# A change to a kernel

A Trainium2 kernel in Tile. Each change is traced through the code before it is run; then its result is given, and at the end why.

## The inputs

From the reference program:

~~~python
D_MODEL = 1024
BATCH = 1
SEQ = 512
DEPTH = 1
DEC_BATCH = 1
DEC_SEQ = 512
PAST_LEN = 128
N_MEM = 256
EPS = 1e-6
S5_WIDTH = D_MODEL // 2
S5_GROUP = 16
S5_GROUPS = S5_WIDTH // S5_GROUP
S5_STATE = 64
DIFF_HEADS = 4
DIFF_DH = D_MODEL // 16
DIFF_VDH = 2 * DIFF_DH
DIFF_QK_WIDTH = 2 * DIFF_HEADS * DIFF_DH
DIFF_WIDTH = DIFF_HEADS * DIFF_VDH
X_HEADS = 4
X_DH = D_MODEL // 8
X_WIDTH = X_HEADS * X_DH
BRANCH_WIDTH = D_MODEL // 2
N_BRANCH = 3
D_FF = -(-8 * D_MODEL // (3 * 256)) * 256
ROPE_THETA = 500000.0
ROPE_DIM = DIFF_DH // 4
Q_BLOCK = 128
IN_SPLITS = (S5_WIDTH,
             S5_WIDTH + DIFF_QK_WIDTH,
             S5_WIDTH + 2 * DIFF_QK_WIDTH,
             S5_WIDTH + 2 * DIFF_QK_WIDTH + DIFF_WIDTH,
             S5_WIDTH + 2 * DIFF_QK_WIDTH + DIFF_WIDTH + X_WIDTH)
IN_COLS = IN_SPLITS[-1] + N_BRANCH * D_MODEL
kernel_name = 'hybrid_s5_diffattn_memory_encoder'
~~~

The reference program's inputs, by name, type and shape:

~~~text
x_prompt: float32 [1, 512, 1024]
x_sample: float32 [1, 512, 1024]
mem_prompt: float32 [1, 256, 1024]
mem_sample: float32 [1, 256, 1024]
norm_mix: float32 [1, 1024]
norm_mem: float32 [1, 1024]
w_in: float32 [1, 1024, 5632]
s5_lambda_re: float32 [1, 2, 32, 64]
s5_lambda_im: float32 [1, 2, 32, 64]
s5_log_step: float32 [1, 2, 32]
s5_b_re: float32 [1, 2, 32, 64, 16]
s5_b_im: float32 [1, 2, 32, 64, 16]
s5_c_re: float32 [1, 2, 32, 16, 64]
s5_c_im: float32 [1, 2, 32, 16, 64]
s5_d: float32 [1, 512]
s5_w_glu: float32 [1, 512, 512]
s5_b_glu: float32 [1, 512]
diff_lambda_q1: float32 [1, 64]
diff_lambda_k1: float32 [1, 64]
diff_lambda_q2: float32 [1, 64]
diff_lambda_k2: float32 [1, 64]
diff_subln: float32 [1, 128]
w_mem_kv: float32 [1, 1024, 1024]
w_up: float32 [1, 3, 512, 1024]
w_out: float32 [1, 1024, 1024]
norm_ffn: float32 [1, 1024]
w_ffn_in: float32 [1, 1024, 5632]
w_ffn_out: float32 [1, 2816, 1024]
norm_final: float32 [1024]
~~~

## The kernel

This version passes the check below. Parts that the changes do not touch are left out, as marked.

~~~python
import math
from contextlib import ExitStack, contextmanager
import numpy as np
import concourse.bass as bass
import concourse.tile as tile
from concourse import mybir
from concourse._compat import with_exitstack
F32 = mybir.dt.float32
F32R = mybir.dt.float32r
I32 = mybir.dt.int32
AF = mybir.ActivationFunctionType
ALU = mybir.AluOpType
AX = mybir.AxisListType
PSUM = bass.MemoryType.PSUM
DRAM = bass.MemoryType.DRAM
P = 128
L = 512
DM = 1024
KD = DM // P
NS = 2
NT = NS * L
EPS = 1e-6
NMEM = 256
FF = 2816
KFF = FF // P
T = 8
NC = L // T
G = 32
VISITS = ((0, 0, 2), (1, 0, 3), (2, 0, 3), (3, 0, 4), (0, 2, 5), (1, 3, 6), (2, 3, 6), (3, 4, 7), (0, 5, 9), (1, 6, 9),
          (2, 6, 9), (3, 7, 9))
NPAIR = 9
NPREP = (16, 28)
NG = (7, 6, 3)
NWARM = 10
SCAN = (33, 40, 47, 53, 60)
ROUND = 12582912.0
# ... lines 37 to 39 left out
    def __init__(self, tc, eng):
        self.tc, self.eng, self.on = tc, eng, False
    def put(self, ins):
        if self.on:
            self.tc.keep_in_program_order(ins)
        return ins
    def matmul(self, *args, **kw):
        return self.put(self.eng.matmul(*args, **kw))
    def transpose(self, *args, **kw):
        return self.put(self.eng.transpose(*args, **kw))
@with_exitstack
def encoder(ctx: ExitStack, tc: tile.TileContext, a, out):
    nc = tc.nc
    V, S, PO, PE = nc.vector, nc.scalar, nc.gpsimd, InOrder(tc, nc.tensor)
    cst = ctx.enter_context(tc.tile_pool(name="cst", bufs=1))
    edge = ctx.enter_context(tc.tile_pool(name="edge", bufs=1, side="right"))
    pad_r = edge.tile([P, 248], F32, name="pad_r")
    V.memset(pad_r, 0.0)
    wp = ctx.enter_context(tc.tile_pool(name="wp", bufs=2))
    rp = ctx.enter_context(tc.tile_pool(name="rp", bufs=2))
    V.memset(rp.tile([P, 184], F32, name="pad_c", bufs=1), 0.0)
    pools = {}
    def open_tags(es, side=None, **tags):
        for tag, n in tags.items():
            pools[tag] = es.enter_context(tc.tile_pool(name=tag, bufs=n, side=side, reuse_waits="tile"))
    def open_banks(**tags):
        bank_es.close()
        for tag, n in tags.items():
            pools[tag] = bank_es.enter_context(tc.tile_pool(name=tag, bufs=n, space=PSUM, reuse_waits="tile"))
# ... lines 69 to 72 left out
    drp = ctx.enter_context(tc.tile_pool(name="drp", bufs=1, space=DRAM))
    def slot(tag, shape=(P, NT), dt=F32, name="sl"):
        return pools[tag].tile(list(shape), dt, tag=tag, name=name)
    def bank(tag="mm"):
        return pools[tag].tile([P, 512], F32, tag=tag, name="bk" + tag)
    def aux():
        return bank("tr")
    ident = cst.tile([P, P], F32, name="ident")
    vec = cst.tile([P, N_VEC], F32, name="vec")
    nc.scalar.dma_start(vec, a["vecs"])
    onec = cst.tile([P, 2], F32, name="onec")
    V.memset(onec, 1.0)
    V.memset(cst.tile([P, 8], F32, name="pad_l"), 0.0)
    epsc = cst.tile([P, 1], F32, name="epsc")
    S.activation(out=epsc, in_=onec[:, 0:1], func=AF.Sqrt)
    S.activation(out=epsc, in_=onec[:, 0:1], func=AF.Copy, scale=EPS)
    def vcol(name, i=0):
        o = VEC[name][0] + i
        return vec[:, o : o + 1]
    def split(hi, lo, src, scale=None):
        if scale is None:
            h = S.copy(hi, src)
            l_ = V.tensor_tensor(out=lo, in0=src, in1=hi.bitcast(F32), op=ALU.subtract)
        else:
            h = S.activation(out=hi, in_=src, func=AF.Copy, scale=scale)
            l_ = V.scalar_tensor_tensor(out=lo, in0=src, scalar=scale, in1=hi.bitcast(F32), op0=ALU.mult, op1=ALU.subtract)
        return h, l_
    last_w = last_s = None
    def weight(src, n=DM, tag=None):
        nonlocal last_w, last_s
        wf = wp.tile([P, DM], F32, tag="wf", name="wf")
        last_w = nc.sync.dma_start(wf[:, :n], src)
        wh, wl = (slot(tag, dt=F32R, name=n_) if tag else wp.tile([P, DM], F32R, tag=n_, name=n_) for n_ in ("wh", "wl"))
        last_s = split(wh[:, :n], wl[:, :n], wf[:, :n])
        return wh, wl
    last_mm = None
    def mm3(outs, wh, wl, xs, k, nk):
        nonlocal last_mm
        ws = slice(k * P, (k + 1) * P)
        for s, (xh, xl) in enumerate(xs):
            PE.matmul(outs[s], wh[:, ws], xh, start=(k == 0), stop=False)
            PE.matmul(outs[s], wh[:, ws], xl, start=False, stop=False)
        for s, (xh, xl) in enumerate(xs):
            last_mm = PE.matmul(outs[s], wl[:, ws], xh, start=False, stop=(k == nk - 1))
    def proj(src, hi, lo, nk=KD, seqs=(0, 1)):
        wh, wl = weight(src, nk * P)
        outs = []
        for s in seqs:
            cs = slice(s * L, (s + 1) * L)
            outs.append(bank())
            for k in range(nk):
                mm3(outs[-1:], wh, wl, [(hi[k][:, cs], lo[k][:, cs])], k, nk)
        return outs
    def sum_sq(acc, x_, first, n=L, eng=PO):
        if first:
            S.square(acc[:, :n], x_)
        else:
            sq = rp.tile([P, L], F32, tag="nsq", name="nsq", bufs=2)
            S.square(sq[:, :n], x_)
            eng.tensor_tensor(out=acc[:, :n], in0=acc[:, :n], in1=sq[:, :n], op=ALU.add)
    def new_acc():
        return rp.tile([P, L], F32, tag="acc", name="acc", bufs=2)
    def rstd(acc, n, nt=4):
        ss = aux()
        for t in range(nt):
            PE.matmul(ss[:, t : t + 1], acc[:, t * P : (t + 1) * P], onec[:, 0:1], start=(t == 0), stop=(t == nt - 1))
        return factor(ss, n, nt)
    def factor(ss, n, nt=4, bias=epsc):
        rs = rp.tile([P, 4], F32, tag="rs", name="rs", bufs=4)
        S.activation(out=rs[:, :nt], in_=ss[:, :nt], func=AF.Sqrt, scale=1.0 / n, bias=bias)
        V.reciprocal(rs[:, :nt], rs[:, :nt])
        bc = aux()
        for t in range(nt):
            PE.transpose(bc[:, t * P : (t + 1) * P], rs[:, t : t + 1].broadcast_to([P, P]), ident)
        return rs, bc
    open_banks(mm=4, tr=4)
    bD = drp.tile([3, 4, P, NT], F32, name="bD")
    gD = drp.tile([24, P, NT], F32, name="gD")
    mD = drp.tile([4, P, 2, L], F32, name="mD")
    yD = drp.tile([512, T, NS, NC], F32, name="yD")
    uD = drp.tile([512, T, NS, NC], F32, name="uD")
# ... lines 154 to 161 left out
    def mem_part(i):
        mt_ = slot("ld", [P, 2, L], name="mt")
        for j in range(2):
            nc.sync.dma_start(mt_[:, j], a["memT"][:, 2 * i + j, :])
            split(mh[i][:, j, :], ml[i][:, j, :], mt_[:, j, :], scale=vcol("norm_mem", 2 * i + j))
    last_sq = None
    def sums(src, tag="wb", ss=None, ts=range(4)):
        nonlocal last_sq
        if ss is None:
            ss = rp.tile([P, 4], F32, tag="ss", name="ss", bufs=3)
        for t in ts:
            tk = slot(tag, [P, DM], name="tk")
            nc.sync.dma_start(tk, src[t])
            last_sq = S.activation(out=tk, in_=tk, func=AF.Square, accum_out=ss[:, t : t + 1])
        return ss
    xt = [slot("su", [P, KD, L], name="xt0"), [slot("wb", [P, 2, L], name="xt1") for _ in range(4)]]
    xt = [[xt[0][:, k] for k in range(KD)], [xt[1][k // 2][:, k % 2] for k in range(KD)], xt[0], xt[1]]
    def x_load(s, ts=range(4)):
        for i in ts:
            nc.sync.dma_start(xt[2][:, 2 * i : 2 * i + 2] if s == 0 else xt[3][i], a["xT"][s, :, 2 * i : 2 * i + 2, :])
    def x_norm(s, bc, ks):
        cs = slice(s * L, (s + 1) * L)
        for k in ks:
            x_ = xt[s][k]
            V.scalar_tensor_tensor(out=x_, in0=x_, scalar=vcol("norm_mix", k), in1=bc, op0=ALU.mult, op1=ALU.mult)
            S.copy(xh[k][:, cs], x_)
            V.tensor_tensor(out=xl[k][:, cs], in0=x_, in1=xh[k].bitcast(F32)[:, cs], op=ALU.subtract)
# ... lines 189 to 208 left out
    def mem_v(c, w):
        wh, wl = w
        if c == 0:
            ob.extend(bank() for _ in range(4))
        for im in [(i,) for i in range(4)] if c == 3 else [range(4)]:
            for n, (x_, w_) in enumerate(((mhk, wh), (mlk, wh), (mhk, wl))):
                for kt in (2 * c, 2 * c + 1):
                    wsl = slice((kt % 2) * L, (kt % 2) * L + L)
                    for i in im:
                        PE.matmul(ob[i], x_[kt][:, i * P : (i + 1) * P], w_[:, wsl], start=(kt == 0 and n == 0),
                                  stop=(kt == KD - 1 and n == 2))
    def queued():
        return tc.issue_after(last_w.ins)
    @contextmanager
    def yielding(sp):
        with tc.issue_after(sp[0].ins), tc.issue_after(sp[1].ins):
            yield
# ... lines 226 to 228 left out
    wf = wp.tile([P, DM], F32, tag="wf", name="wf")
    wh, wl = (wp.tile([P, DM], F32R, tag=n_, name=n_) for n_ in ("wh", "wl"))
# ... lines 231 to 249 left out
    norm = []
    mem_k(2, mw[2], lambda: norm.append(factor(ss0, DM)[1]))
    mw.append(weight(a["w_mv"][0]))
    with queued():
# ... lines 254 to 295 left out
    def x_of(k, s):
        return xh[k][:, s * L : (s + 1) * L], xl[k][:, s * L : (s + 1) * L]
# ... lines 298 to 310 left out
    def behind():
        return tc.issue_after(last_mm.ins)
    def gates(n):
        for _ in range(n):
            t = next(todo)
            o = proj(a["w_in"][20 + t], xh, xl)
            gt = slot("ld", name="gt")
            for s in range(NS):
                cs = slice(s * L, (s + 1) * L)
                S.activation(out=gt[:, cs], in_=o[s], func=AF.Tanh, scale=0.5)
            nc.sync.dma_start(gD[t], gt)
    next(s5)
# ... lines 323 to 336 left out
    rpp = res_.enter_context(tc.tile_pool(name="rope", bufs=1, side="right", reuse_waits="tile"))
    rope = []
    for nm in ("c", "s"):
        r_ = rpp.tile([P, L], F32, tag=f"r{nm}", name=f"r{nm}")
# ... lines 341 to 344 left out
    wD = {(m, p): drp.tile([P, n, 2, P], F32, name=f"wD{m}_{p}") for m, p, n in pieces if n}
    def raw_in(raw, m, p, whole=True):
        f = slice(2 * p * P, (2 * p + 2) * P)
        nc.sync.dma_start(raw[:, 1:3], a["w_fo"][m, :, f].rearrange("p (a n) -> p a n", n=P))
        if whole:
            return nc.sync.dma_start(raw[:, 0::3], a["w_fo"][m + 4, :, f].rearrange("p (a n) -> p a n", n=P))
        f = slice((2 * p + 1) * P, (2 * p + 2) * P)
        return nc.sync.dma_start(raw[:, 3], a["w_fo"][m + 4, :, f])
    def raw_sums(raw):
        a21, a11, a12, a22 = (raw[:, i] for i in range(4))
        PO.tensor_tensor(out=a22, in0=a21, in1=a22, op=ALU.add)
        PO.tensor_tensor(out=a21, in0=a11, in1=a21, op=ALU.subtract)
        PO.tensor_tensor(out=a11, in0=a22, in1=a11, op=ALU.subtract)
        return PO.tensor_tensor(out=a12, in0=a12, in1=a11, op=ALU.subtract)
    def prepare(es_, todo_):
        pq = es_.enter_context(tc.tile_pool(name="pq", bufs=1, side="right", reuse_waits="tile"))
        raws = []
        def load():
            if len(raws) < len(todo_):
                raws.append(pq.tile([P, 4, P], F32, tag="raw", name="raw", bufs=4))
                with queued():
                    raw_in(raws[-1], *todo_[len(raws) - 1][:2])
        def part(n_, j, w_):
            m, p, _ = todo_[n_]
            k = w_.shape[1]
            hl = pq.tile([P, k, 2, P], F32R, tag=f"hl{k}", name="hl", bufs=k // 2)
            split(hl[:, :, 0], hl[:, :, 1], w_, scale=0.5)
            nc.sync.dma_start(wD[m, p][:, j : j + k], hl.bitcast(F32))
        for _ in range(3):
            load()
        yield
        for n_, (m, p, k) in enumerate(todo_):
            load()
            if k == 7:
                part(n_, 4, raws[n_][:, 1:4])
            if k == 7 or n_ == 0:
                raw_sums(raws[n_])
                yield
            part(n_, 0, raws[n_])
            if n_ + 1 < len(todo_) and todo_[n_ + 1][2] == 4:
                raw_sums(raws[n_ + 1])
            yield
    def half_piece(behind_=()):
        with ExitStack() as es_:
            for i_ in behind_:
                es_.enter_context(tc.issue_after(i_.ins))
            return next(prep, None)
# ... lines 392 to 395 left out
    for t in range(4):
# ... lines 397 to 402 left out
        V.tensor_tensor(out=ut, in0=ut, in1=yt, op=ALU.mult)
        S.activation(out=ut, in_=ut, func=AF.Tanh, scale=math.sqrt(2.0 / math.pi))
        V.scalar_tensor_tensor(out=yt, in0=ut, scalar=1.0, in1=yt, op0=ALU.add, op1=ALU.mult)
        for s in range(NS):
            split(*(z_[t][:, s * L : (s + 1) * L].rearrange("p (j c) -> p j c", j=T) for z_ in (zh, zl)), yt[:, :, s, :], scale=0.5)
        zs.append(yt)
    gates(NG[2])
    with behind():
        mrs = cst.tile([P, 4], F32, name="mrs")
# ... lines 412 to 415 left out
    bh = rp.tile([P, 4], F32, tag="bh", name="bh")
    V.tensor_scalar_mul(bh, vec[:, VEC["s5_b_glu"][0] : VEC["s5_b_glu"][0] + 4], 0.5)
    for t in range(4):
        o = proj(a["w_glu"][t], zh, zl, 4)
        sg = slot("zt", name="sg")
        for s in range(NS):
            S.activation(out=sg[:, s * L : (s + 1) * L], in_=o[s], func=AF.Tanh, scale=0.5, bias=bh[:, t : t + 1])
        for s in range(NS):
            g_ = sg[:, s * L : (s + 1) * L].rearrange("p (j c) -> p j c", j=T)
# ... lines 425 to 428 left out
    def softmax_parts(pool, col, sc, n, scale, nm, sums=None, bufs=2):
        nonlocal last_x
        nb = col.tile([P, 1], F32, tag=nm + "nb", name="nb")
        V.tensor_reduce(out=nb, in_=sc, axis=AX.X, op=ALU.max, negate=True)
        if scale != 1.0:
            V.tensor_scalar_mul(nb, nb, scale)
        e = pool.tile([P, n], F32, tag=nm + "e", name="e", bufs=bufs)
        sm = col.tile([P, 1], F32, tag=nm + "s", name="sm") if sums is None else sums
        last_x = S.activation(out=e, in_=sc, func=AF.Exp, bias=nb, scale=scale, accum_out=sm)
        if sums is not None:
            return e, sm
        r = col.tile([P, 1], F32, tag=nm + "r", name="r")
# ... lines 441 to 445 left out
    g04 = cst.tile([P, 1], F32, name="g04")
    V.tensor_scalar_mul(g04, vcol("diff_subln"), 0.5 * (1.0 - LAMBDA_INIT))
    mkh, mkl, mvh, mvl = [], [], [], []
    def memory(i):
# ... lines 450 to 452 left out
        if i < 2:
            V.tensor_tensor(out=mt_, in0=mt_, in1=mbc.unsqueeze(1).broadcast_to([P, 2, L]), op=ALU.mult)
            split(th, tl, mt_)
        else:
            for j in range(2):
                split(th[:, j], tl[:, j], mt_[:, j], scale=mrs[:, 2 * i - 4 + j : 2 * i - 3 + j])
        if i < 2:
            mkh.extend(th[:, j] for j in range(2))
# ... lines 461 to 466 left out
    open_banks(mm=2, sc=3, tr=2, oo=1)
    open_tags(phase, xT=4)
    xa = phase.enter_context(tc.tile_pool(name="xa", bufs=2, reuse_waits="tile"))
    xcol = phase.enter_context(tc.tile_pool(name="xcol", bufs=2, reuse_waits="tile"))
    pes = ExitStack()
    prep = prepare(pes, pieces[: NPREP[0]])
    next(prep)
    queue = []
    owed = 0
    def fill(n):
        nonlocal owed
        owed += n
        while owed > 0 and queue:
            r = next(queue[0], None)
            if r is None:
                queue.pop(0)
            else:
                owed -= r
        if not queue:
            owed = 0
    def finish(g):
        while any(g is g_ for g_ in queue):
            fill(1)
    def units(src, hi, lo, use, nk=KD):
        wh, wl = weight(src, nk * P)
        for s in range(NS):
            cs = slice(s * L, (s + 1) * L)
            o = bank()
            for k in range(nk):
                mm3([o], wh, wl, [(hi[k][:, cs], lo[k][:, cs])], k, nk)
                if k == nk - 1:
                    use(s, o)
                if k % 2 == 1:
                    yield 6
    def gate_units():
        t = next(todo)
        gt = slot("ld", name="gt")
        def use(s, o):
            S.activation(out=gt[:, s * L : (s + 1) * L], in_=o, func=AF.Tanh, scale=0.5)
        yield from units(a["w_in"][20 + t], xh, xl, use)
        nc.sync.dma_start(gD[t], gt)
    def v_units(hf, res):
        ws = [weight(a["w_v"][hf, c]) for c in range(2)]
        for s in range(NS):
            vh, vl = (slot("v2" if hf == 1 and s == 0 else "v", [P, 4, 256], F32R, n_) for n_ in ("vh", "vl"))
            for i2 in range(2):
                ob = bank()
                for kt in range(KD):
                    wh, wl = ws[kt // 4]
                    wsl = slice(kt % 4 * 256, kt % 4 * 256 + 256)
                    for i in range(2):
                        dst = ob[:, i * 256 : i * 256 + 256]
                        tk = slice(s * L + (2 * i2 + i) * P, s * L + (2 * i2 + i + 1) * P)
                        PE.matmul(dst, xh[kt][:, tk], wh[:, wsl], start=(kt == 0 and i == 0), stop=False)
                        PE.matmul(dst, xh[kt][:, tk], wl[:, wsl], start=False, stop=False)
                        PE.matmul(dst, xl[kt][:, tk], wh[:, wsl], start=False, stop=(kt == KD - 1 and i == 1))
                    if kt == KD - 1:
                        split(*(v_[:, 2 * i2 : 2 * i2 + 2, :].rearrange("p t n -> p (t n)") for v_ in (vh, vl)), ob)
                    if kt % 2 == 1:
                        yield 6
            res.append((vh, vl))
    qs, qs_in = {}, []
    def xq_units(h):
        def use(s, o):
            qs[h, s] = tuple(xa.tile([P, L], F32R, tag=n_, name=n_, bufs=3) for n_ in ("qh", "ql"))
            qs_in[:] = split(*qs[h, s], o)
        return units(a["w_in"][16 + h], xh, xl, use)
    v0, v1, dq0 = [], [], {}
    for _ in xq_units(0):
# ... lines 536 to 539 left out
    lp = phase.enter_context(tc.tile_pool(name="lam", bufs=1, reuse_waits="tile"))
    lv = lp.tile([P, 4, 64], F32, tag="lv", name="lv", bufs=1)
    nc.sync.dma_start(lv, a["lamv"])
    V.tensor_tensor(out=lv[:, 0:2, :], in0=lv[:, 0:2, :], in1=lv[:, 2:4, :], op=ALU.mult)
    ld = lp.tile([P, 2], F32, tag="ld", name="ld", bufs=1)
    V.tensor_reduce(out=ld, in_=lv[:, 0:2, :], axis=AX.X, op=ALU.add)
    le = exp_small(nc, lp, ld, 2)
    nlam = cst.tile([P, 1], F32, name="nlam")
    V.tensor_scalar(out=nlam, in0=le[:, 1:2], scalar1=1.0, scalar2=-LAMBDA_INIT, op0=ALU.mult, op1=ALU.add)
    V.tensor_tensor(out=nlam, in0=nlam, in1=le[:, 0:1], op=ALU.subtract)
    xq = {h: xq_units(h) for h in range(1, 4)}
    queue += [xq[1], gate_units(), xq[2], xq[3], v_units(0, v0), gate_units(), units(a["w_in"][4], xh, xl, dq0.__setitem__)]
    PE.on = True
    steps = [(h, s, lt) for h in range(4) for s in range(NS) for lt in range(4)]
    es, pT = {}, {}
    AHEAD = 2
    for i in range(-AHEAD, len(steps) + 1):
        if i + AHEAD < len(steps):
            h, s, lt = steps[i + AHEAD]
            if h and s == lt == 0:
                finish(xq[h])
            ms = slice(s * NMEM, (s + 1) * NMEM)
            qh, ql = (q_[:, lt * P : (lt + 1) * P] for q_ in qs[h, s])
            sc = bank("sc")
            PE.matmul(sc[:, :NMEM], qh, mkh[h][:, ms], start=True, stop=False)
            PE.matmul(sc[:, :NMEM], qh, mkl[h][:, ms], start=False, stop=False)
            PE.matmul(sc[:, :NMEM], ql, mkh[h][:, ms], start=False, stop=True)
            e, r = softmax_parts(xa, xcol, sc[:, :NMEM], NMEM, P ** -0.5, "x", bufs=3)
            last_e = last_x, V.tensor_scalar_mul(e, e, r)
            es[i + AHEAD] = e
        fill(9 if i == 0 else 5)
        if 0 <= i < len(steps):
            h, s, lt = steps[i]
            if lt == 0:
                pT[h, s] = tuple(slot("xT", [P, 2, L], F32R, n_) for n_ in ("xpTh", "xpTl"))
            e = es.pop(i)
            tr = aux()
            for j in range(2):
                PE.transpose(tr[:, j * P : (j + 1) * P], e[:, j * P : (j + 1) * P], ident)
            split(*(p_[:, :, lt * P : (lt + 1) * P] for p_ in pT[h, s]), tr[:, : 2 * P].rearrange("p (j q) -> p j q", j=2))
        fill(5 if i < len(steps) else 15)
        if i > 0 and steps[i - 1][2] == 3:
            h, s, _ = steps[i - 1]
            pTh, pTl = pT.pop((h, s))
            oo = bank("oo")
            hs = slice(h * P, (h + 1) * P)
            for j in range(2):
                PE.matmul(oo, mvh[s][:, j, hs], pTh[:, j, :], start=(j == 0), stop=False)
                PE.matmul(oo, mvh[s][:, j, hs], pTl[:, j, :], start=False, stop=False)
                PE.matmul(oo, mvl[s][:, j, hs], pTh[:, j, :], start=False, stop=(j == 1))
            osb = xa.tile([P, L], F32, tag="osb", name="xosb", bufs=1)
            S.copy(osb, oo)
            nc.sync.dma_start(bD[2, h, :, s * L : (s + 1) * L], osb)
        half_piece(last_e)
    while queue:
        fill(6)
    assert next(prep, None) is None
    pes.close()
    phase.close()
    open_banks(mm=2, sc=2, tr=1, oo=1)
    open_tags(phase, v2=2, qk=12, pL=3, pH=1)
    aes = ExitStack()
    ap_ = aes.enter_context(tc.tile_pool(name="att", bufs=2, reuse_waits="tile"))
    acol = aes.enter_context(tc.tile_pool(name="acol", bufs=2, reuse_waits="tile"))
    mask = [(i + 8) if i < 8 else (i - 8 if i < 16 else i) for i in range(32)]
    MAPS = (slice(0, 64), slice(64, P))
    turned, turn_no = [], 0
    def settle(upto=None):
        while turned and (upto is None or turned[0][0] <= upto):
            turned.pop(0)[1]()
    def rotated(is_q):
        hl = tuple(slot("qk", [P, NT], F32R, n_) for n_ in ("rh", "rl"))
        def use(s, o):
            settle()
            hi, lo = (t_[:, s * L : (s + 1) * L] for t_ in hl)
            t1 = ap_.tile([P, L], F32, tag="t1", name="t1", bufs=1)
            V.tensor_tensor(out=t1, in0=o, in1=rope[0], op=ALU.mult)
            t2 = ap_.tile([P, L], F32, tag="t2", name="t2", bufs=1)
            V.stream_shuffle(t2, o, mask)
            PO.tensor_tensor(out=t2, in0=t2, in1=rope[1], op=ALU.mult)
            PO.tensor_tensor(out=t1, in0=t1, in1=t2, op=ALU.add)
            turned.append((turn_no, lambda: split(hi, lo, t1, scale=0.125 if is_q else None)))
        return hl, use
    qk = {}
    def qk_units(h, is_q):
        qk[h, is_q], use = rotated(is_q)
        yield from units(a["w_in"][(4 if is_q else 8) + h], xh, xl, use)
    mg = [None] * KD
    mgh, mgl = [None] * KD, [None] * KD
    def merge_load(n, t):
        yt = slot("ld", name="yt")
        nc.sync.dma_start(yt, bD[n, t])
        return yt
    def merge_split(b, n, t, tag, yt):
        h_, l_ = (slot(tag, [P, NT], F32R, f"{n_}{t}") for n_ in ("yh", "yl"))
        split(h_, l_, yt, scale=(0.125, None, 0.5)[n])
        b[0][t], b[1][t] = h_, l_
    def merge_units(n, b, m, first=False, last=False):
        gt = slot("ld", name="gl")
        nc.sync.dma_start(gt, gD[n * KD + m])
        if first:
            mg[m] = slot("mg", name=f"mg{m}")
        def use(s, o):
            cs = slice(s * L, (s + 1) * L)
            dst = mg[m] if first else gt
            V.scalar_tensor_tensor(out=dst[:, cs], in0=gt[:, cs], scalar=1.0, in1=o, op0=ALU.add, op1=ALU.mult)
        yield from units(a["w_up"][n, m], *b, use, 4)
        if not first:
            PO.tensor_tensor(out=mg[m], in0=mg[m], in1=gt, op=ALU.add)
        if last:
            mgh[m] = slot("ms", [P, NT], F32R, f"mgh{m}")
            mgl[m] = slot("ms", [P, NT], F32R, f"mgl{m}")
            split(mgh[m], mgl[m], mg[m])
    mes, zes = ExitStack(), ExitStack()
    b0, b1, b2 = (([None] * 4, [None] * 4) for _ in range(3))
    b2_in = []
    b1_in = []
    def merges():
        res_.close()
        xp_es.close()
        open_tags(mes, side="right", mg=8, y=8)
        for m in range(KD):
            yield from merge_units(0, b0, m, first=True)
            if 3 <= m < 7:
                with tc.issue_after(last_s[0].ins):
                    merge_split(b2, 2, m - 3, "y", b2_in[m - 3])
            if 2 <= m < 6:
                b2_in.append(merge_load(2, m - 2))
        for m in range(KD):
            yield from merge_units(2, b2, m)
            if m == 2:
                open_tags(zes, side="right", z=4)
            if m in (2, 3):
                merge_split(b1, 1, m - 2, "z", merge_load(1, m - 2))
            elif m in (4, 5):
                b1_in.append(merge_load(1, m - 2))
    qk[0, True], use = rotated(True)
    for s in range(NS):
        use(s, dq0[s])
    for g_ in (qk_units(0, False), qk_units(1, True)):
        for _ in g_:
            pass
    dk = {h: qk_units(h, False) for h in range(1, 4)}
    v1_ = v_units(1, v1)
    queue += [gate_units(), dk[1], qk_units(2, True), gate_units(), dk[2], v1_, qk_units(3, True), gate_units(), dk[3],
              gate_units(), merges()]
    s0, ss, osb = {}, {}, {}
    pl, ods = {}, {}
    eD = drp.tile([16, 4, 4, 32, 2 * P], F32, name="eD")
    def scores(i):
        nonlocal last_e
        h, s, qt = steps[i]
        cs = slice(s * L, (s + 1) * L)
        if h and s == qt == 0:
            finish(dk[h])
        if s == qt == 0:
            settle()
        if qt == 0:
            s0[h, s] = acol.tile([P, 4], F32, tag="s0", name="s0", bufs=3)
        (qh, ql), (kh, kl) = qk[h, True], qk[h, False]
        sc = [pools["sc"].tile([P, 2, L], F32, tag="sc", name="bksc") for _ in range(2)]
        for t in range(2):
            qs_ = slice(s * L + (qt + t) * P, s * L + (qt + t + 1) * P)
            for q_, k_ in ((qh, kh), (qh, kl), (ql, kh)):
                for mp, rows in enumerate(MAPS):
                    PE.matmul(sc[t][:, mp], q_[rows, qs_], k_[rows, cs], start=(k_ is kh and q_ is qh), stop=(q_ is ql))
        eT = ap_.tile([P, 4, 4, 2, 32], F32, tag="eT", name="eT", bufs=1)
        for t in range(2):
            nb = acol.tile([P, 2], F32, tag="dnb", name="nb")
            V.tensor_reduce(out=nb, in_=sc[t], axis=AX.X, op=ALU.max, negate=True)
            e0, e1 = (ap_.tile([P, L], F32, tag=f"d{mp}e", name="e", bufs=2 - mp) for mp in range(2))
            sm0, sm1 = s0[h, s][:, qt + t : qt + t + 1], acol.tile([P, 1], F32, tag="ds", name="sm")
            S.activation(out=e0, in_=sc[t][:, 0], func=AF.Exp, bias=nb[:, 0:1], accum_out=sm0)
            last_x = S.activation(out=e1, in_=sc[t][:, 1], func=AF.Exp, bias=nb[:, 1:2], accum_out=sm1)
            r1 = acol.tile([P, 1], F32, tag="dr", name="r")
            V.reciprocal(r1, sm1)
            V.scalar_tensor_tensor(out=r1, in0=r1, scalar=nlam, in1=sm0, op0=ALU.mult, op1=ALU.mult)
            V.scalar_tensor_tensor(out=e0, in0=e1, scalar=r1, in1=e0, op0=ALU.mult, op1=ALU.add)
# ... lines 718 to 723 left out
    def turn(u):
        lo, hi = pl[u], slot("pH", [P, 4, 2 * P], F32R, "pH")
        split(hi, lo, lo.bitcast(F32))
        pT[u] = tuple(t_.rearrange("p g (j n) -> p j g n", j=4) for t_ in (hi, lo))
    def outputs(u):
        h, s, qt = steps[2 * u]
        if h == 2 and s == 0:
            finish(v1_)
        vh, vl = (v1 if h >= 2 else v0)[s]
        vs = slice((h % 2) * P, (h % 2) * P + P)
        pH, pL = pT.pop(u)
        if qt == 0:
            ods[h, s] = bank("oo")
            osb[h, s] = rp.tile([P, L], F32, tag="nsq", name="osb", bufs=2)
        cs = slice(qt * P, (qt + 2) * P)
        od = ods[h, s][:, cs]
        for j in range(4):
            PE.matmul(od, vh[:, j, vs], pH[:, j, :], start=(j == qt == 0), stop=False)
            PE.matmul(od, vh[:, j, vs], pL[:, j, :], start=False, stop=False)
            PE.matmul(od, vl[:, j, vs], pH[:, j, :], start=False, stop=(j == 3 and qt == 2))
        if qt == 2:
            for a_ in range(2):
# ... lines 746 to 748 left out
    def squares(i):
        h, s, _ = steps[i]
        tr = aux()
        ss[h, s] = rp.tile([P, 4], F32, tag="ss", name="ss", bufs=3)
        for t in range(4):
            PE.transpose(tr[:, t * P : (t + 1) * P], osb[h, s][:, t * P : (t + 1) * P], ident)
        sq = new_acc()
        for t in range(4):
            S.activation(out=sq[:, t * P : (t + 1) * P], in_=tr[:, t * P : (t + 1) * P], func=AF.Square,
                         accum_out=ss[h, s][:, t : t + 1])
        V.scalar_tensor_tensor(out=s0[h, s], in0=s0[h, s], scalar=EPS * P, in1=s0[h, s], op0=ALU.mult, op1=ALU.mult)
        V.tensor_tensor(out=ss[h, s], in0=ss[h, s], in1=s0[h, s], op=ALU.add)
    def normed(i):
        h, s, _ = steps[i]
        _, bc = factor(ss[h, s], P, bias=0.0)
        V.scalar_tensor_tensor(out=osb[h, s], in0=osb[h, s], scalar=g04, in1=bc, op0=ALU.mult, op1=ALU.mult)
        nc.sync.dma_start(bD[1, h, :, s * L : (s + 1) * L], osb[h, s])
    n, first = len(steps), {}
    for i in range(-1, n + 4):
        if i % 2 and i + 1 < n:
            scores(i + 1)
        fill(10 if i < n - 1 else 16)
        settle(turn_no - 2)
        turn_no += 1
        fill(10)
        settle(turn_no - 2)
        turn_no += 1
        if i % 2 and 2 < i <= n + 1:
            outputs(i // 2 - 1)
        if i % 2 == 0 and 1 < i <= n:
            turn(i // 2 - 1)
        if 2 < i <= n + 2 and steps[i - 3][2] == 3:
            squares(i - 3)
        if i > 3 and steps[i - 4][2] == 3:
            normed(i - 4)
        if i in (17, 19, 21, 23):
            t = (0, 1, 3, 2)[(i - 17) // 2]
            with yielding(last_e):
                merge_split(b0, 0, t, "v" if t == 3 else "qk", first[t])
        if i in (15, 17, 19, 21):
            t = (0, 1, 3, 2)[(i - 15) // 2]
            first[t] = merge_load(0, t)
    aes.close()
    while queue:
        fill(24)
    assert next(todo, None) is None
    PE.on = False
    phase.close()
    ves.close()
    open_banks(mm=6, tr=2)
# ... lines 799 to 803 left out
    for m in range(KD):
        for _ in merge_units(1, b1, m, last=True):
            pass
    zes.close()
# ... lines 808 to 812 left out
    aps = aes.enter_context(tc.tile_pool(name="ffs", bufs=1, side="right", reuse_waits="tile"))
    ses = ExitStack()
    open_tags(ses, side="right", x1=4, xr=2, ts=1)
    x1D = drp.tile([KD, P, NT], F32, name="x1D")
    x1 = {}
    accs = [new_acc() for _ in range(NS)]
    def out_tile(m, s, w):
        cs = slice(s * L, (s + 1) * L)
        xr = slot("xr", [P, L], name="xr")
        nc.sync.dma_start(xr, a["xT"][s, :, m, :])
        ps = bank()
        for k in range(KD):
            mm3([ps], w[0], w[1], [(mgh[k][:, cs], mgl[k][:, cs])], k, KD)
        V.tensor_tensor(out=x1[m][:, cs], in0=ps, in1=xr, op=ALU.add)
        nc.sync.dma_start(x1D[m, :, cs], x1[m][:, cs])
        sum_sq(accs[s], x1[m][:, cs], m == 0)
    last_p = None
    def quad_sums(xa_, xb_, tag="ts", third=PO):
        nonlocal last_p
        b11, b12, b21, b22 = xa_[:, 0:L], xa_[:, L:NT], xb_[:, 0:L], xb_[:, L:NT]
        t_ = slot(tag, [P, 4, L], name="ts")
        V.tensor_tensor(out=t_[:, 0], in0=b12, in1=b11, op=ALU.subtract)
        last_p = third.tensor_tensor(out=t_[:, 2], in0=b22, in1=b12, op=ALU.subtract)
        V.tensor_tensor(out=t_[:, 1], in0=b22, in1=t_[:, 0], op=ALU.subtract)
        V.tensor_tensor(out=t_[:, 3], in0=b21, in1=t_[:, 1], op=ALU.subtract)
        return t_
    def quad_room(i):
        j = i // 2 % 2
        return slot(f"th{j}", [P, 7, L], F32R, "th"), slot(f"tl{j}", [P, 7, L], F32R, "tl")
    last_q = None
    def quad_split(i, xa_, xb_, t_):
        nonlocal last_q
        th, tl = quad_room(i)
        split(th[:, 0], tl[:, 0], xa_[:, 0:L])
        split(th[:, 1:3].rearrange("p a n -> p (a n)"), tl[:, 1:3].rearrange("p a n -> p (a n)"), xb_)
        split(th[:, 3:5], tl[:, 3:5], t_[:, 0:2])
        last_q = split(th[:, 5:7], tl[:, 5:7], t_[:, 2:4])
        return th, tl
    def operands(i, third=PO):
        xa_, xb_ = x1[i], x1[i + 4]
        S.activation(out=xa_, in_=xa_, func=AF.Copy, scale=vcol("norm_ffn", i))
        V.tensor_scalar_mul(xb_, xb_, vcol("norm_ffn", i + 4))
        return quad_split(i, xa_, xb_, quad_sums(xa_, xb_, third=third))
    H = 4 * P
    last_ws = None
    def weights4(i):
        nonlocal last_w, last_ws
        a1, a2 = (wp.tile([P, DM], F32, tag="wf", name="wf") for _ in range(2))
# ... lines 861 to 863 left out
        def sp(pool, src, sfx, *names):
            n = len(names) * H
            nonlocal last_s
            wh, wl = (pool.tile([P, DM], F32R, tag=t_ + sfx, name=t_, bufs=2) for t_ in ("wh", "wl"))
            last_s = split(wh[:, :n], wl[:, :n], src)
            for j, nm in enumerate(names):
                res[nm] = (wh[:, j * H : (j + 1) * H], wl[:, j * H : (j + 1) * H])
# ... lines 871 to 904 left out
    last_d = PO.tensor_copy(rp.tile([P, 4], F32, tag="rs", name="mark", bufs=4)[:, :1], ops[-1][1].bitcast(F32)[:, 6, L - 1 :])
    ses.close()
    ap2 = phase.enter_context(tc.tile_pool(name="ffn", bufs=1, reuse_waits="tile"))
    fes = ExitStack()
    aD = [drp.tile([P, NT], F32, name=f"aD{i}") for i in range(KFF)]
    def product(ps, w, o, ks=range(4)):
        wh, wl = w
        for k in ks:
            th, tl = ops[k]
            ws_ = slice(k * P, (k + 1) * P)
            PE.matmul(ps, wh[:, ws_], th[:, o], start=(k == 0), stop=False)
            PE.matmul(ps, wh[:, ws_], tl[:, o], start=False, stop=False)
            PE.matmul(ps, wl[:, ws_], th[:, o], start=False, stop=(k == 3))
    SEVEN = (("A11", 0), ("S2", 4), ("A12", 1), ("S3", 5), ("S1", 3), ("A22", 6), ("S4", 2))
# ... lines 919 to 941 left out
    def summed(tag, p_, other, bufs=1):
        nonlocal last_sum
        t_ = (rp if tag == "nsq" else ap2).tile([P, L], F32, tag=tag, name=tag, bufs=bufs)
        last_sum = V.tensor_tensor(out=t_, in0=p_, in1=other, op=ALU.add)
        return t_
    def quadrants(ps, p0, other=("up", "gf")):
        nonlocal last_c
        p1 = ap2.tile([P, L], F32, tag="p1", name="p1")
        last_c = S.copy(p1, p0)
        u2 = summed("u2", next(ps), p1)
        c11 = summed("gf", next(ps), p1, 2)
        u3 = summed("u3", next(ps), u2)
        p5 = next(ps)
        u4 = summed("p1", p5, u2)
        c22 = summed("up", p5, u3, 2)
        c21 = summed(other[0], next(ps), u3, 2)
        return c11, summed(other[1], next(ps), u4, 2), c21, c22
    def act_pair(p, tag="ts", third=PO):
        xa_, xb_ = slot("ld", name="fa"), slot("ld", name="fb")
        nc.sync.dma_start(xa_, aD[2 * p])
        nc.sync.dma_start(xb_, aD[2 * p + 1])
        return xa_, xb_, quad_sums(xa_, xb_, tag, third)
    def all7(i):
        wg = weights4(i)
        with yielding(last_q):
            w = next(wg)
        with tc.issue_after(last_p.ins if i > 1 else last_d.ins):
            for _ in wg:
                pass
        return w
    nxt_w, last_t = res0, None
    for i in range(KFF):
        w = nxt_w or all7(i)
        nxt_w = None
        if i == 4:
            prep = prepare(pes, pieces[NPREP[0] : NPREP[1]])
            next(prep)
        elif i == KFF - 3:
            assert next(prep, None) is None
            pes.close()
            open_tags(fes, side="right", tsa=1, tsb=1)
        if i == KFF - 1:
            with tc.issue_after(last_s[1].ins):
                acts = [act_pair(0, "tsa"), act_pair(1, "tsb", V)]
            PE.on = True
        ps = products(i, w)
        p0 = next(ps)
# ... lines 989 to 993 left out
        ac = ap2.tile([P, NT], F32, tag="ac", name="ac")
        def activate(s, gf, up):
            nonlocal last_t
            cs = slice(s * L, (s + 1) * L)
            V.tensor_tensor(out=gf, in0=gf, in1=accs[s], op=ALU.mult)
            last_t = S.activation(out=ac[:, cs], in_=gf, func=AF.Tanh, scale=0.5)
            PO.tensor_tensor(out=up, in0=up, in1=accs[s], op=ALU.mult)
            V.scalar_tensor_tensor(out=ac[:, cs], in0=ac[:, cs], scalar=1.0, in1=gf, op0=ALU.add, op1=ALU.mult)
            V.tensor_tensor(out=ac[:, cs], in0=ac[:, cs], in1=up, op=ALU.mult)
# ... lines 1003 to 1023 left out
    def pair_in():
        pairs.append(quad_split(len(pairs), *act_pair(len(pairs))))
    nb = KFF - 2 * NPAIR
    kept, lasts = [], []
    def last_rows(m):
        return a["w_fo"][m, :, 2 * NPAIR * P :]
    def keep(n):
        if not kept:
            lasts.extend(quad_room(NPAIR + 1))
        for _ in range(n):
            i = len(kept)
            if i % 2 == 0:
                lasts[2:] = [slot("ld", [P, 2, L], name="fw")]
            k0, k1, raw = lasts
            with queued():
                nc.sync.dma_start(raw[:, i % 2], last_rows(i))
            kept.append((k0[:, i - 1], k1[:, i - 1], raw[:, i % 2]) if i else raw[:, 0])
    n_w, last_7, last_h, last_r = 0, None, None, None
    def w_room(n):
        nonlocal n_w
        n_w += 1
        tag = ("wf", "wf", "wh", "wl", "wh", "wl")[n_w % 6]
        return wp.tile([P, DM], F32R, tag=tag, name="w7")[:, : n * 2 * P].rearrange("p (j h c) -> p j h c", h=2, c=P)
    def weights7(i, m, p, n):
        nonlocal last_w, last_7, last_h, last_r
        raw = None
        if n < 7:
            raw = (slot("ld", [P, L], name="fr") if n == 0 and i % 2 and i < len(pieces) - 2 else new_acc()).rearrange(
                "p (a n) -> p a n", n=P)
            last_w = raw_in(raw, m, p, n == 0)
# ... lines 1054 to 1078 left out
    n_p, held = 0, []
# ... lines 1080 to 1151 left out
    PE.on = False
    def ones(ss, sq, n, start=False, stop=False):
        for t in range(n // P):
            PE.matmul(ss[:, t : t + 1], sq[:, t * P : (t + 1) * P], onec[:, 0:1], start=(start and t == 0),
                      stop=(stop and t == n // P - 1))
    def column_sums(acc, n):
        ss = aux()
        ones(ss, acc, n, True, True)
        return ss
    def scaled(m, c0, n):
        S.activation(out=y[m][:, c0 : c0 + n], in_=y[m][:, c0 : c0 + n], func=AF.Copy, scale=vcol("norm_final", m))
# ... lines 1163 to 1189 left out
    for c, n in ((0, L), (L, L // 2), (L + L // 2, L // 2)):
        acc = new_acc()
        for m in range(KD):
            if c == 0:
                if m == 0:
                    wh, wl = (wp.tile([P, DM], F32R, tag=n_, name=n_) for n_ in ("wh", "wl"))
# ... lines 1196 to 1215 left out
            sq = rp.tile([P, L], F32, tag="nsq", name="nsq", bufs=2)
# ... lines 1217 to 1230 left out
LAMBDA_INIT = 0.8 - 0.6 * math.exp(-0.3 * 0)
VEC = {}
N_VEC = 0
# ... lines 1234 to 1237 left out
def exp_small(nc, pool, x, n):
    V = nc.vector
    def tl(nm):
        return pool.tile([P, n], F32, tag=f"ex{n}{nm}", name="ex" + nm, bufs=1)
# ... lines 1242 to 1256 left out
def s5_gen(k):
    tc, nc, a, slot, aux, drp, ident = k.tc, k.nc, k.a, k.slot, k.aux, k.drp, k.ident
    V, S, PO, PE = nc.vector, nc.scalar, nc.gpsimd, nc.tensor
    st, pre, rt = ExitStack(), ExitStack(), ExitStack()
    k.open_tags(st, su=1)
    sp = st.enter_context(tc.tile_pool(name="s5", bufs=1, reuse_waits="tile"))
    cp = rt.enter_context(tc.tile_pool(name="s5c", bufs=1, side="right", reuse_waits="tile"))
    V.memset(cp.tile([P, 64], F32, name="pad_s"), 0.0)
    k.open_tags(rt, side="right", it=3, wb=6)
    k.open_tags(pre, mem=5)
    pp = pre.enter_context(tc.tile_pool(name="s5p", bufs=1, reuse_waits="tile"))
    yield
    lr, li, ls = (pp.tile([P, G], F32, tag="m_" + n_, name=n_) for n_ in ("lr", "li", "ls"))
# ... lines 1270 to 1272 left out
    def sm(nm, n=G):
        return pp.tile([P, n], F32, tag="m_" + nm, name=nm)
# ... lines 1275 to 1279 left out
    E = sm("E")
# ... lines 1281 to 1309 left out
    pr = pp.tile([P, 9, G], F32, name="pr")
    pi = pp.tile([P, 9, G], F32, name="pi")
# ... lines 1312 to 1316 left out
    V.scalar_tensor_tensor(out=pi[:, 1, :], in0=E, scalar=1.0, in1=sn, op0=ALU.add, op1=ALU.mult)
    def cmul(eng, outr, outi, ar, ai, br, bi, t1, t2):
        eng.tensor_tensor(out=t1, in0=ar, in1=br, op=ALU.mult)
        eng.tensor_tensor(out=t2, in0=ai, in1=bi, op=ALU.mult)
        eng.tensor_tensor(out=outr, in0=t1, in1=t2, op=ALU.subtract)
        eng.tensor_tensor(out=t1, in0=ar, in1=bi, op=ALU.mult)
        eng.tensor_tensor(out=t2, in0=ai, in1=br, op=ALU.mult)
        eng.tensor_tensor(out=outi, in0=t1, in1=t2, op=ALU.add)
    ta, tb = (pp.tile([P, 512], F32, name=n_) for n_ in ("ta", "tb"))
# ... lines 1326 to 1343 left out
    br, bi = pp.tile([P, G, 16], F32, name="br"), pp.tile([P, G, 16], F32, name="bi")
    cr, cn = cp.tile([P, G, 16], F32, name="cr"), cp.tile([P, G, 16], F32, name="cn")
# ... lines 1346 to 1351 left out
    b_r, b_i = cp.tile([P, G, 16], F32, name="b_r"), cp.tile([P, G, 16], F32, name="b_i")
# ... lines 1353 to 1355 left out
    qr, qi = cp.tile([P, 8, G], F32, name="qr"), cp.tile([P, 8, G], F32, name="qi")
    xr_, xi_ = cp.tile([P, 8, G], F32, name="xr_"), cp.tile([P, 8, G], F32, name="xi_")
# ... lines 1358 to 1362 left out
    l8r = sp.tile([P, 2, G, NS], F32, name="l8r")
    l8i = sp.tile([P, 2, G, NS], F32, name="l8i")
# ... lines 1365 to 1370 left out
    def by_group(v, o):
        return v[:, 8 * o : 8 * o + 8, :].unsqueeze(2).broadcast_to(sh4)
    def by_token(v, o):
        return v[:, :, 8 * o : 8 * o + 8].rearrange("p e g -> p g e").unsqueeze(3).broadcast_to(sh4)
    def cprod(tag, ar, ai, xr, xi, sub):
        tiles = [slot(tag, [P, 8, 8 if sub else 9, 16], name=n_) for n_ in ("cxr", "cxi")]
        for o_, x1, x2, op in ((tiles[0], ar, ai, ALU.subtract if sub else ALU.add), (tiles[1], ai, ar, ALU.add if sub else ALU.subtract)):
            o_ = o_[:, :, 0:8, :]
            t1 = slot(tag, sh4, name="ct1")
            V.tensor_tensor(out=t1, in0=x1, in1=xr, op=ALU.mult)
            V.tensor_tensor(out=o_, in0=x2, in1=xi, op=ALU.mult)
            V.tensor_tensor(out=o_, in0=t1, in1=o_, op=op)
        return tiles
    def input_weights(o):
        res = []
        for w_ in cprod("it", by_group(b_r, o), by_group(b_i, o), by_token(qr, o), by_token(qi, o), True):
            w_ = w_.rearrange("p g e h -> p (g e h)")
            t_ = slot("wb", [P, 8 * P], name="wb")
            for g4 in range(2):
                tr = aux()
                for g in range(4):
                    PE.transpose(tr[:, g * P : (g + 1) * P], w_[:, (4 * g4 + g) * P : (4 * g4 + g + 1) * P], ident)
                S.copy(t_[:, g4 * 512 : g4 * 512 + 512], tr)
            res.append(t_)
        return res
    wbs = [input_weights(o) for o in range(3)]
    yield
    gD = drp.tile([G, 16, 15, 16], F32, name="gD5")
    cD = drp.tile([4, 2, P, 8, 144], F32, name="cD")
    l48 = cp.tile([P, 2, 8, 48], F32, name="l48")
    PO.memset(l48, 0.0)
    V.memset(cp.tile([P, 160], F32, name="pad_s"), 0.0)
    def output_weights(o):
# ... lines 1404 to 1422 left out
        for g4, kp in enumerate(kps):
            gk = cp.tile([112, 2, 144], F32, tag="gk", name="gk", bufs=2)
# ... lines 1425 to 1439 left out
    ss = st.enter_context(tc.tile_pool(name="s5s", bufs=1, reuse_waits="tile"))
    st_t = ss.tile([P, 2, G, NS, NC], F32, name="st")
# ... lines 1442 to 1460 left out
    for i in range(2, NC):
        p_ = sp.tile([P, 2, G * NS], F32, tag="p_", name="p_")
        q_ = sp.tile([P, 2, G * NS], F32, tag="q_", name="q_")
# ... lines 1464 to 1473 left out
    def kernels_in(o):
        w_ = slot("ow", [P, 8, P], name="w_")
        gv = gD[8 * o : 8 * o + 8].rearrange("g h t q -> h g (t q)")
        for j in range(8):
            nc.sync.dma_start(w_[j * 16 : (j + 1) * 16], gv[:, :, (7 - j) * 16 : (7 - j) * 16 + 128])
        return w_
    def c_in(o):
        c_r, c_n = (slot("oc", [P, 8, 144], name=n_) for n_ in ("c_r", "c_n"))
        nc.sync.dma_start(c_r, cD[o, 0])
        nc.sync.dma_start(c_n, cD[o, 1])
        return c_r, c_n
# ... lines 1485 to 1515 left out
def _tok(x):
    return x.reshape(NC, T, *x.shape[1:]).swapaxes(0, 1).reshape(L, *x.shape[1:])
def _mtiles(w):
    K, M = w.shape
    return np.ascontiguousarray(w.reshape(K // P, P, M // P, P).transpose(2, 1, 0, 3)).reshape(M // P, P, K)
def _moving(w, kc):
    K, N = w.shape
    return np.ascontiguousarray(w.reshape(K // (P * kc), kc, P, N).transpose(0, 2, 1, 3)).reshape(K // (P * kc), P, kc * N)
def _cols(v):
    return v.reshape(-1, P).T
def _rope():
    inv = (1.0 / (500000.0 ** (np.arange(0, 16, 2, dtype=np.float64) / 16.0))).astype(np.float32)
    ang = (np.arange(L, dtype=np.float32)[:, None] * inv[None, :]).astype(np.float64)
    cos, sin = _tok(np.cos(ang)), _tok(np.sin(ang))
    c, s = np.ones((P, L)), np.zeros((P, L))
    for b in (0, 64):
        c[b : b + 8], c[b + 8 : b + 16] = cos.T, cos.T
        s[b : b + 8], s[b + 8 : b + 16] = -sin.T, sin.T
    c, s = c.astype(np.float32), s.astype(np.float32)
    return {"rope_c": c, "rope_s": s}
# ... lines 1536 to 1574 left out
def unlayout(o):
    y = o.transpose(0, 3, 2, 1).reshape(NS, T, NC, DM).swapaxes(1, 2).reshape(NS, 1, L, DM)
    return np.ascontiguousarray(y[0]), np.ascontiguousarray(y[1])
def kernel(**inputs):
    import concourse.bacc as bacc
    from concourse.bass_utils import run_bass_kernel_spmd
    arrays = {"in_" + k_: v_ for k_, v_ in layout(inputs).items()}
    nc = bacc.Bacc("TRN2", target_bir_lowering=False, num_devices=1, dynamic_dma_scratch_size=1024)
    a = {k_[3:]: nc.dram_tensor(k_, v_.shape, F32, kind="ExternalInput").ap() for k_, v_ in arrays.items()}
    out = nc.dram_tensor("out_y", (NS, P, KD, L), F32, kind="ExternalOutput").ap()
    with tile.TileContext(nc, schedule_with_timeline_sim=True) as tc:
        encoder(tc, a, out)
    r = run_bass_kernel_spmd(nc, [arrays], core_ids=[0])
    return unlayout(r.results[0]["out_y"])
~~~

## The check

Each version is built for the chip and then run in the instruction-level simulator with its race detector on. The run must end, and the outputs must be finite and agree with the reference within bounds. A version can fail by a data race, a semaphore race, a deadlock, NaN or inf, wrong values, a read of memory that it has not written, or a refusal by the build. The simulator fills memory that was never written with NaN and refuses most reads of bytes that still belong to an earlier tile. Tile gives a tile its slot at its first write; tiles of one tag take their slots in the order in which the code first writes them, while other ready work may be reordered; a deadlock over slots is found when the kernel is built.

## Change 1, to the kernel above

~~~diff
--- before.py
+++ after.py
@@ -604,10 +604,10 @@
     mask = [(i + 8) if i < 8 else (i - 8 if i < 16 else i) for i in range(32)]
     MAPS = (slice(0, 64), slice(64, P))
     turned, turn_no = [], 0
-    def settle(upto=None):
-        while turned and (upto is None or turned[0][0] <= upto):
-            turned.pop(0)[1]()
-    def rotated(is_q):
+    def settle(upto=None, head=4):
+        while turned and (turned[0][0] <= upto if upto is not None else any(t_[1] <= head for t_ in turned)):
+            turned.pop(0)[2]()
+    def rotated(h, is_q):
         hl = tuple(slot("qk", [P, NT], F32R, n_) for n_ in ("rh", "rl"))
         def use(s, o):
             settle()
@@ -618,11 +618,11 @@
             V.stream_shuffle(t2, o, mask)
             PO.tensor_tensor(out=t2, in0=t2, in1=rope[1], op=ALU.mult)
             PO.tensor_tensor(out=t1, in0=t1, in1=t2, op=ALU.add)
-            turned.append((turn_no, lambda: split(hi, lo, t1, scale=0.125 if is_q else None)))
+            turned.append((turn_no, h, lambda: split(hi, lo, t1, scale=0.125 if is_q else None)))
         return hl, use
     qk = {}
     def qk_units(h, is_q):
-        qk[h, is_q], use = rotated(is_q)
+        qk[h, is_q], use = rotated(h, is_q)
         yield from units(a["w_in"][(4 if is_q else 8) + h], xh, xl, use)
     mg = [None] * KD
     mgh, mgl = [None] * KD, [None] * KD
@@ -673,7 +673,7 @@
                 merge_split(b1, 1, m - 2, "z", merge_load(1, m - 2))
             elif m in (4, 5):
                 b1_in.append(merge_load(1, m - 2))
-    qk[0, True], use = rotated(True)
+    qk[0, True], use = rotated(0, True)
     for s in range(NS):
         use(s, dq0[s])
     for g_ in (qk_units(0, False), qk_units(1, True)):
@@ -681,7 +681,7 @@
             pass
     dk = {h: qk_units(h, False) for h in range(1, 4)}
     v1_ = v_units(1, v1)
-    queue += [gate_units(), dk[1], qk_units(2, True), gate_units(), dk[2], v1_, qk_units(3, True), gate_units(), dk[3],
+    queue += [dk[1], gate_units(), qk_units(2, True), dk[2], qk_units(3, True), v1_, gate_units(), dk[3], gate_units(),
               gate_units(), merges()]
     s0, ss, osb = {}, {}, {}
     pl, ods = {}, {}
@@ -693,7 +693,7 @@
         if h and s == qt == 0:
             finish(dk[h])
         if s == qt == 0:
-            settle()
+            settle(head=h)
         if qt == 0:
             s0[h, s] = acol.tile([P, 4], F32, tag="s0", name="s0", bufs=3)
         (qh, ql), (kh, kl) = qk[h, True], qk[h, False]
~~~

### Trace

1. The diff in order.
- `settle` gains `head=4`. With `upto` given the test is unchanged; otherwise it pops from the front while any entry has head <= `head`. The callable moves to index 2.
- `rotated` takes `h`; entries become `(turn_no, h, lambda)`. Tags touched: "qk" (12 slots), `t1` and `t2` (1 slot each).
- `qk_units` and the direct call pass `h`, with 0 for the direct call.
- `queue` is reordered: was gate, dk1, q2, gate, dk2, v1, q3, gate, dk3, gate, merges; now dk1, gate, q2, dk2, q3, v1, gate, dk3, gate, gate, merges. Tags touched: "qk", `t1`, `t2`, "v", "v2", "ld", "wf/wh/wl", banks "mm".
- `scores` calls `settle(head=h)` where it called `settle()`.

2. Tuple and closure. `turned[0][0]` is still the turn, `t_[1]` is the head, `[2]` is callable. The printed callers of `rotated` all pass `h`. The lambda binds `hi, lo, t1` of one `use` call and `is_q` of one `rotated` call, so late binding cannot mix halves. Plain `settle()` in `use` has head 4, and heads are 0 to 3, so it empties the list. At most one entry is therefore ever pending. Popping from the front cannot pass over a needed one.

3. Is `t1` (bufs=1) overwritten while a deferred split still needs it? `use` begins with `settle()`, so the split reading the old `t1` is written in the code before the next `t1` is first written. Tile then orders slot reuse on that reader. Closed.

4. Does `scores(0)` at i=-1 read operands that are not yet split? Before the loop the uses are q0 s=0,1, k0 s=0,1, q1 s=0,1. Each use settles its predecessor, so only q1 s=1 is pending, with head 1. `settle(head=0)` finds no head <= 0 and leaves it. `scores(0)` reads `qk[0, True]` and `qk[0, False]`, both fully written.
The leftover goes next. dk1 is now first, and its s=0 `use` falls on the step 18 to 24. The budget is 20 at the end of i=-1 and 30 after the first fill of i=0, so `use` runs there and settles q1 s=1. Head 1 is first scored at i=7. The first write of q1's pair was its s=0 half, so the "qk" order is unchanged.

5. Pace of the queue. `units` yields 8 times 6, that is 48; `v_units` yields 16 times 6, that is 96. The budget at the end of trip i is 20(i+2). New spans: dk1 0-48, gate 48-96, q2 96-144, dk2 144-192, q3 192-240, v1 240-336, gate 336-384, dk3 384-432, gates 432-528. v1 had 48+48+48+48+48=240 in front of it before, and has 240 now.

6. Are later heads split before they are scored?
- Head 1 at `scores(8)`, i=7: dk1 ended at 48, and its s=1 entry settles within two turns.
- Head 2 at `scores(16)`, i=15: q2 ended at 144 and dk2 at 192 (i=8).
- Head 3 at `scores(24)`, i=23: q3 ended at 240. dk3 reaches 432 in the first fill of i=20 (budget 430), is stamped turn 42, and is popped by `settle(turn_no - 2)` in i=21 when turn_no is 44.
`finish(dk[h])` and `settle(head=h)` would force the k side anyway, and q3 precedes dk3 in the queue. No stale read remains.

7. "qk" holds 6 pairs. q0, k0, q1, k1, q2, k2 fill it. Does the earlier q3 ask for a slot whose reader comes later in the kept PE order? q3's s=0 `use` is the step to 216, in the second fill of i=9; its split follows in i=10. q3 needs q0's pair, whose last readers are in `scores(6)`, called at the top of i=5. Those matmuls stand earlier in PE order and do not wait on q3. No cycle.

8. The following pairs. `merge_split(b0, 0, 0, "qk")` is at the end of i=17 and needs k0's pair, free since i=5. dk3 starts in i=18, has its first `use` at 408 in the first fill of i=19 (turn 40), and is split in i=20. `merge_split` of t=1, at the end of i=19, precedes it and needs q1's pair, last read in `scores(14)`, i=13. k3 then takes k1's pair, free at the same point. t=2 at i=23 needs q2's pair, last read in `scores(22)`, i=21. Every release lies earlier in program order than its taker.

9. "v" and "v2". The depth of "v" is on an omitted line. v1's span is unchanged: its s=1 first split is at 312, in the first fill of i=14. Even if only four slots exist, v0[0] is last read by `outputs(5)` at the end of i=13, which is before it. `finish(v1_)` is needed at `outputs(8)`, i=19, and v1 ended at 336, about i=15. Closed.

10. "ld" is also opened out of sight, so overlap is compared. The second gate writes `gt` at 360 (i=16) while `first[0]`, loaded at i=15, lives; its split at i=17 precedes the load of t=1, and `gt` is sent out at the start of i=18. The third gate writes at 456 (i=21) beside the t=3 tile, whose split at i=21 precedes the load of t=2. Two are live at most. In the old order the gate at 384-432 wrote at 408 (i=19) beside the t=1 tile, so two live were already needed. Each `gt` is released by its own DMA, with no dependence on a later load.

11. `todo` count. Four `gate_units()` before and four now, taken in the same order; `gD[t]` is complete before `merges` loads it, and the DRAM tile dependency orders that. `assert next(todo, None) is None` still holds on this count.

12. Weights and banks. Generators run one after another, so q3 before v1 means `weight` takes the two-deep `wh/wl` after q3's predecessor has been read; v1's two weights wait only on earlier matmuls. The "mm" bank of a rotated half is freed by the DVE reads of `o`, which wait for `t1`, which waits for a split already shown to have a slot. `merges` closes the rope pool after dk3's last read of `rope`; a pending split reads only `t1`.

13. Operands, engines and shapes are untouched; only emission order changes, and semaphores are Tile's. `scores` lines 718 to 723 are omitted, and the verdict does not rest on them. The riskiest new access is q1's s=1 split left pending across `scores(0)`; `settle()` at the head of dk1's `use` closes it well before head 1. q3's earlier claim on q0's pair is closed by `scores(6)` at i=5. No fault was found; the forecast is a pass.

Verdict before the run: it passes the check (chance of passing: 92 in 100).

### Result

The version passed the check. It also gave the right result on a Trainium2 chip.

## Why change 1 passed

A near version deadlocked:

~~~text
DeadlockException: Deadlock detected!
Tile vh_5962 (needed by I-6061, InstTensorCopy from kernel.py::94) is waiting for a slot of tag 'v' of pool 'v' (bufs=4); all of that tag's slots are held by vh_4409, vh_4666, vl_4410, vl_4667.
Tile bkmm_6198 (needed by I-6199, InstMatmult from kernel.py::47) is waiting for a slot of tag 'mm' of pool 'mm' (bufs=2); all of that tag's slots are held by bkmm_5964, bkmm_6063.
Tile wf_6805 (needed by I-6806, InstDMACopy from kernel.py::104) is waiting for a slot of tag 'wf' (without tag= or offset=, a tile's tag is its name) of pool 'wp' (bufs=2); all of that tag's slots are held by wf_6485, wf_6642.
[cut]
~~~

From that version to this one:

~~~diff
--- before.py
+++ after.py
@@ -682,5 +682,5 @@
     dk = {h: qk_units(h, False) for h in range(1, 4)}
     v1_ = v_units(1, v1)
-    queue += [dk[1], gate_units(), qk_units(2, True), v1_, dk[2], qk_units(3, True), gate_units(), dk[3], gate_units(),
+    queue += [dk[1], gate_units(), qk_units(2, True), dk[2], qk_units(3, True), v1_, gate_units(), dk[3], gate_units(),
               gate_units(), merges()]
     s0, ss, osb = {}, {}, {}
~~~

The tightest place is tag `v`. The rule comes from the code and the message: with `PE.on`, matmuls keep program order, so a matmul that waits on a slot taker must not stand ahead of the readers that free the slot.

`v_units(1, v1)` takes `v2` for s=0 and `v` for s=1. The message gives `v` four slots, all held; the holders are likely v0's two pairs. v0[0] is last read by `outputs(5)`, at the end of i=13.

In the passing queue 240 units stand before `v1_`, so its first `v` split comes on the step from 306, in the first fill of i=14 (budget 310), after `outputs(5)`. The line that holds it is `queue += [dk[1], gate_units(), qk_units(2, True), dk[2], qk_units(3, True), v1_, ...`.

The near version put `v1_` after 144 units. That split fell on the step from 210, in i=9's second fill, and needed `vh_5962`. The two `mm` banks `bkmm_5964` and `bkmm_6063`, likely v1's s=1 outputs, then stayed unread. `bkmm_6198`, likely dk2's first bank, was asked for in i=11, and its matmul stands before `outputs(5)` in PE order. So the release could not come. The `wf_6805` line is likely a consequence.

The trace in hindsight. The forecast was right, and step 9 decided it: v1's first `v` split in i=14, v0[0]'s last read at the end of i=13. Step 9's four slots were an assumption about a left-out line; the near version's message confirms `bufs=4`.

Step 4 is false where it says "30 after the first fill of i=0, so `use` runs there": the fourth step of dk1 starts at 18 consumed, the budget after i=-1 is 20, and `while owed > 0` runs it in i=-1's second fill, still after `scores(0)`.

Step 9 leaves out the other `v` taker, `merge_split` of t=3 at i=21, which comes after `outputs(7)` at i=17. Step 10 did not see the depth of `ld` and compared overlap with the old order; the pass settles that for the build.

To carry over. When generators in a work queue are reordered around matmuls kept in program order, recount the trip in which each first writes a slot of a full tag, and check that the last reader of the slot it takes is issued in an earlier place.
